# Two-layer transformer trunk with pooling, grouped-query and latent attention, gated FFN

A Trainium2 kernel in Tile, and a series of changes to it. Each change is traced through the code, then its result is given.

The kernel runs `L = 2` layers over 512 tokens and 1024 features: a windowed pooling branch, a grouped-query branch and a latent-attention branch, each scaled by a gate, then an output projection and a gated feed-forward block. Weights arrive as one stream of pieces: `w_dma` loads transfers on `SY`, `w_split` cuts each piece into a high and a low float32r half in the six-slot `hlp` pool, and `wnext` hands the halves to `mm3`, which issues three matmuls into a PSUM bank. Scalar and Vector drain the banks, Pool works only on SBUF, and blocks are transposed by a Vector transpose plus a round trip through DRAM. A build-time `Clock` with keys (`done`, `need`, `chain`) decides the order in which instructions are traced and, through `pick` and `soonest`, which engine or bank some steps use. Data dependences and tile slots then order the engines through semaphores that the framework inserts.

## The inputs

The reference program's inputs, by name, type and shape:

~~~text
x: float32 [1, 512, 1024]
attn_norm_g: float32 [2, 1024]
w_in: float32 [2, 1024, 4768]
mla_q_norm_g: float32 [2, 256]
mla_w_uq: float32 [2, 256, 768]
mla_kv_norm_g: float32 [2, 128]
mla_w_ukv: float32 [2, 128, 1024]
mla_q_head_g: float32 [2, 96]
mla_k_head_g: float32 [2, 96]
gqa_q_head_g: float32 [2, 64]
gqa_k_head_g: float32 [2, 64]
pool_w: float32 [2, 4, 128, 128]
pool_scale: float32 [2, 512]
w_branch_mla: float32 [2, 512, 1024]
w_branch_gqa: float32 [2, 512, 1024]
w_branch_pool: float32 [2, 512, 1024]
w_out: float32 [2, 1024, 1024]
ffn_norm_g: float32 [2, 1024]
ffn_w_up: float32 [2, 1024, 5632]
ffn_conv_w: float32 [2, 3, 5632]
ffn_conv_b: float32 [2, 5632]
ffn_w_down: float32 [2, 2816, 1024]
~~~

## The kernel

This version passes the check below. Parts that the changes do not touch are left out, as marked.

~~~python
import heapq
from contextlib import ExitStack
import numpy as np
import concourse.bass as bass
import concourse.tile as tile
from concourse import mybir
from concourse._compat import with_exitstack
F32 = mybir.dt.float32
F32R = mybir.dt.float32r
I32 = mybir.dt.int32
AF = mybir.ActivationFunctionType
ALU = mybir.AluOpType
AX = mybir.AxisListType
PSUM = bass.MemoryType.PSUM
P = 128
T = 512
D = 1024
KC = D // P
L = 2
EPS = 1e-6
GRID_W = 64
D_FF = 2816
FC = D_FF // P
WINDOWS = (2, 4, 8, 16)
SLOT = 512
NSLOT = 47
WIDE = 528
NWIDE = 5
RAW = 3
EXTRA = (("q", 2, (2, 5)), ("n", 2, (6, 7)), ("v", 1, (1, 3)))
SOONER = {1: 3 * KC, 0: 6 * KC}
LAG = {2: 1, 1: 4, 0: 8}
PRO = 0.47
PRE_A = 16
PRE_B = 8
LA = 3
END = object()
OUT_ORDER = [(0, 0), (1, 0), (0, 1), (1, 1)] + [(m, h) for m in range(2, KC) for h in range(2)]
RSQRT_BITS = 1597463007.0
SLACK = 35
PLAN = {"gqa": (-4.2, -1.0, -0.2, 0.0, 0.65, 2.411, 4.57, 32.003),
        "mla": (-6.2, -2.9, -1.0, 0.1, 0.64, 1.678, 1.82, 35.5)}
D_ROW, D_OUT, D_IN, D_LAT = 3.4, 3.2, 4.0, 6.0
D_FREE, D_SUM = 0.8, 2.0
REST = 0.4
W_BIAS = 2.54
C_BIAS = 0.2
PRM_AG, PRM_FG, PRM_PS, PRM_CQ, PRM_CKV = 0, 8, 16, 20, 22
PRM_W0 = 23
PRM_W1 = PRM_W0 + 2 * FC
PRM_W2 = PRM_W1 + 2 * FC
PRM_B = PRM_W2 + 2 * FC
PRM_MQ = PRM_B + 2 * FC
NPRM = PRM_MQ + 2
C_ID, C_CG, C_SG, C_CM, C_SM, C_EDGE, C_GRP, C_SEL = 0, 128, 384, 640, 768, 896, 960, 1088
NCST = C_SEL + 16
def _order(br):
    r, lag = [], LAG[br]
    for m in range(KC + lag):
        r += [(k, pos.index(m)) for k, b, pos in EXTRA if b == br and m in pos]
        if m < KC:
            r.append(("g", m))
        if m >= lag:
            r.append(("b", m - lag))
    return r
WIDTHS = {"g": [T, T], "b": [T], "q": [384, 384], "n": [256], "v": [256]}
UNITS = {"g": KC, "b": 4, "q": 4, "n": 2, "v": 2}
def _widths():
    r = [384] * KC + [T] * 8 + [T] * KC + [288] * 4 + [T] + [288] * 4
    for br in (2, 1, 0):
        late = []
        for k, _ in _order(br):
            if k in "nv":
                late = WIDTHS[k]
            else:
                r += WIDTHS[k][:1] + late + WIDTHS[k][1:]
                late = []
    return r + [T] * (2 * KC) + [T] * (4 * FC) + [T] * (2 * FC)
def _stream():
    pieces, slots = [], []
    for wd in _widths() * L:
        if len(slots) <= KC or slots[-1] + wd > 1024:
            slots.append(0)
        pieces.append((len(slots) - 1, slots[-1], wd))
        slots[-1] += wd
    return pieces, slots
class Filler:
    def __init__(self, gen, total):
        self.gen, self.total, self.done = gen, total, 0
    def step(self):
# ... lines 91 to 98 left out
    def finish(self):
        self.upto(self.total)
        for _ in self.gen:
            raise AssertionError("more units than said")
class Clock:
    SEM = 0.15
    def __init__(self):
        self.now, self.n, self.heap, self.busy = 0.0, 0, [], False
        self.fin, self.free, self.ready = 0.0, {}, {}
        self.source = self.last = None
    def at(self, dt, fn):
        heapq.heappush(self.heap, (self.now + dt, self.n, fn))
        self.n += 1
    def took(self, engine, cost):
# ... lines 113 to 115 left out
        self.fin = max(self.fin, self.free[engine])
    def pop(self):
        t, _, fn = heapq.heappop(self.heap)
        keep, self.now = self.now, t
        busy, self.busy = self.busy, True
        self.fin = t
        fn()
        self.busy = busy
        self.now = keep
# ... lines 125 to 130 left out
    def done(self, *key):
        self.ready[key] = self.fin + self.SEM
    def need(self, *keys):
        for k in keys:
            while k not in self.ready:
                self.pop()
            self.to(self.ready[k])
    def has(self, *keys):
        return all(self.ready.get(k, 1e9) <= self.now for k in keys)
    def chain(self, *steps, after=0.2):
        def go(n, source=None):
            if n == len(steps):
                return
            keys, fn = steps[n] if isinstance(steps[n], tuple) else ((), steps[n])
            late = [self.ready.get(k, self.now + 0.5) for k in keys]
            if late and max(late) > self.now:
                self.at(max(late) - self.now, lambda: go(n))
                return
            self.fin, self.source, self.last = self.now, source, None
            fn()
            source, self.source = self.last, None
            self.at(max(0.0, self.fin - self.now), lambda: go(n + 1, source))
        self.at(after, lambda: go(0))
# ... lines 154 to 156 left out
class Engine:
    TABLE = {AF.Exp: 2, AF.Tanh: 2, AF.Silu: 3}
    def __init__(self, ck, eng, kind):
        self.ck, self.eng, self.kind, self.table = ck, eng, kind, 0
    def _count(self, ap, per, fixed):
# ... lines 162 to 165 left out
    def activation(self, out, in_, func, **k):
        t = self.TABLE.get(func)
        if t and t != self.table and not (t == 2 and func is AF.Tanh and self.table == 3):
            self.table = t
            self.ck.took(self.kind, 1.28)
        self._count(out, 0.00084, 0.09 + 0.09 * (len(k) > 0))
        return self.eng.activation(out, in_, func, **k)
    def _two(self, out, *a):
        self._count(out, *((0.14, 0.1) if ALU.pow in a else (0.002145, 0.127) if self.kind == "Pool" else (0.00105, 0.07)))
    def tensor_tensor(self, out, *a):
        self._two(out, *a)
        return self.eng.tensor_tensor(out, *a)
    def scalar_tensor_tensor(self, out, *a):
        self._two(out)
        return self.eng.scalar_tensor_tensor(out, *a)
    def tensor_reduce(self, out, in_, *a, **k):
        self._two(in_)
        return self.eng.tensor_reduce(out, in_, *a, **k)
    def tensor_scalar(self, out, *a):
        self._count(out, *((0.0043, 0.2) if self.kind == "Pool" else (0.00055, 0.07)))
        return self.eng.tensor_scalar(out, *a)
# ... lines 187 to 192 left out
    def transpose(self, out, in_):
        self._two(out)
        return self.eng.transpose(out, in_)
    def memset(self, out, v):
        self._count(out, 0.0003, 0.06)
        return self.eng.memset(out, v)
@with_exitstack
def trunk(ctx: ExitStack, tc: tile.TileContext, x, w, prm, gb, cst, out):
# ... lines 201 to 204 left out
    V, A, G = Engine(ck, nc.vector, "DVE"), Engine(ck, nc.scalar, "ACT"), Engine(ck, nc.gpsimd, "Pool")
    PE, SY = nc.tensor, nc.sync
    cp = ctx.enter_context(tc.tile_pool(name="cp", bufs=1))
    rawp = ctx.enter_context(tc.tile_pool(name="rawp", bufs=RAW))
    hlp = ctx.enter_context(tc.tile_pool(name="hlp", bufs=LA + 3))
    sp = ctx.enter_context(tc.tile_pool(name="sp", bufs=NSLOT))
    wp = ctx.enter_context(tc.tile_pool(name="wp", bufs=NWIDE))
    sm = ctx.enter_context(tc.tile_pool(name="sm", bufs=2))
    pp = ctx.enter_context(tc.tile_pool(name="pp", bufs=1, space=PSUM))
    dp = ctx.enter_context(tc.tile_pool(name="dp", bufs=1, space=bass.MemoryType.DRAM))
    uid = [0]
    def slot(name, dt=F32):
        uid[0] += 1
        t = sp.tile([P, SLOT], dt, tag="s", name=f"{name}_{uid[0]}")
        return t
    def wide(name):
        uid[0] += 1
        return wp.tile([P, WIDE], F32, tag="w", name=f"{name}_{uid[0]}")
    def small(name, shape, dt=F32, bufs=2):
        uid[0] += 1
        t = sm.tile(shape, dt, tag=name, name=f"{name}_{uid[0]}", bufs=bufs)
# ... lines 226 to 228 left out
    def ps(tag):
        while not banks[tag]:
            ck.pop()
        ck.to(heapq.heappop(banks[tag]))
        uid[0] += 1
        t = pp.tile([P, T], F32, tag=tag, name=f"ps_{tag}_{uid[0]}", bufs=nbank[tag])
        return t
    def soonest(*tags):
# ... lines 237 to 239 left out
        return min(tags, key=lambda t: banks[t][0])
    def free(tag):
        heapq.heappush(banks[tag], ck.fin + ck.SEM)
    def f(ap):
        return ap.bitcast(F32)
    pieces, swidth = _stream()
    soff = np.concatenate([[0], np.cumsum(swidth)]) * P
    st = {"dma": 0, "split": 0, "use": 0}
    raws, halves = {}, {}
    def w_dma():
        i = st["dma"]
        t = slot("raw") if i < KC else rawp.tile([P, 1024], F32, tag="raw", name=f"raw{i}")
        SY.dma_start(t[:, :swidth[i]], w[int(soff[i]):int(soff[i + 1])].rearrange("(p c) -> p c", p=P))
        raws[i] = t
        st["dma"] += 1
    def w_split():
        j = st["split"]
        sl, off, wd = pieces[j]
        while st["dma"] <= sl:
            w_dma()
        r = raws[sl][:, off:off + wd]
        hi = hlp.tile([P, T], F32R, tag="wh", name=f"wh{j}")
        lo = hlp.tile([P, T], F32R, tag="wl", name=f"wl{j}")
        ck.fin = ck.now
        if j == 0:
            V.tensor_copy(hi[:, :wd], r)
        else:
            A.activation(hi[:, :wd], r, AF.Copy)
        e = V if j < KC + 3 else pick(W_BIAS, ck.fin + ck.SEM)
        ck.free[e.kind] = max(ck.free.get(e.kind, 0.0), ck.fin + ck.SEM)
        e.tensor_tensor(lo[:, :wd], r, f(hi[:, :wd]), ALU.subtract)
        done("w", j)
        if j + 1 == len(pieces) or pieces[j + 1][0] > sl:
            at(max(0.0, ck.free[e.kind] - ck.now) + D_FREE, lambda: w_upto(sl + 1 + RAW))
        halves[j] = (hi, lo)
        st["split"] += 1
    def pick(bias, t=0.0):
        t = max(t, ck.now)
        dve, pool = (max(t, ck.free.get(e, 0.0)) for e in ("DVE", "Pool"))
        return V if dve + 0.61 + bias < pool + 1.18 else G
    def w_upto(n):
        while st["dma"] < min(len(swidth), n):
            w_dma()
    def w_ahead(j):
        while st["split"] <= min(j, len(pieces) - 1):
            w_split()
    def wnext():
        j = st["use"]
        w_ahead(j + LA if j > LA else j)
        st["use"] += 1
        need(("w", j))
        return halves.pop(j)
    def mm(o, lhsT, rhs, start, stop):
        PE.matmul(o, lhsT=lhsT, rhs=rhs, start=start, stop=stop)
        ck.to(ck.now + max(0.107, rhs.shape[-1] / 2370.0))
    def turn(o, src):
        PE.transpose(o, src, ident)
        ck.to(ck.now + 0.107)
    def mm3(o, lh, ll, rh, rl, start, stop):
        mm(o, lh, rh, start, False)
        mm(o, lh, rl, False, False)
        mm(o, ll, rh, False, stop)
    XM = cp.tile([P, KC, T], F32, tag="XM", name="XM")
    HH = cp.tile([P, KC, T], F32R, tag="HH", name="HH")
    HL = cp.tile([P, KC, T], F32R, tag="HL", name="HL")
    unit = cp.tile([P, P], F32R, tag="unit", name="unit")
    C = cp.tile([P, NCST], F32, tag="C", name="C")
    xsp = dp.tile([KC, P, T], F32, tag="xsp", name="xsp")
    ident = C[:, C_ID:C_ID + P]
    mhalf = cp.tile([P, 1], F32, tag="mhalf", name="mhalf")
    eps = cp.tile([P, 1], F32, tag="eps", name="eps")
    mask = cp.tile([P, 1], F32, tag="mask", name="mask")
    MQ, MK = [[cp.tile([P, 4, 4, 96], F32, tag=f"{n}{g}", name=f"{n}{g}") for g in range(2)] for n in ("MQ", "MK")]
    prms = []
    for l in range(L):
        t = cp.tile([P, NPRM], F32, tag=f"prm{l}", name=f"prm{l}")
        prms.append(t)
    def split(hi, lo, src, scale=None, eng=None):
        steps = []
        if scale is None:
            steps.append(lambda: A.activation(hi, src, AF.Copy))
            steps.append(lambda: (eng or V).tensor_tensor(lo, src, f(hi), ALU.subtract))
        else:
            steps.append(lambda: A.activation(hi, src, AF.Copy, scale=scale))
            steps.append(lambda: V.scalar_tensor_tensor(lo, src, scale, f(hi), ALU.mult, ALU.subtract))
        return steps
    def norm_steps(gen, kc, g, sq):
        xk = XM[:, kc, :]
        hh, hl = HH[:, kc, :], HL[:, kc, :]
# ... lines 329 to 336 left out
        def add():
            if kc > 0:
                G.tensor_tensor(sq[:, :T], sq[:, :T], t[:, :T], ALU.add)
            done("sq", gen, kc)
        return [hi, lo, add]
    def rsqrt_steps(a, n, key, eng=None):
        if n == 8:
            return [lambda: G.tensor_tensor(a, a, bc(mhalf, [P, 8]), ALU.pow), lambda: done(*key)]
        y = small("y0", [P, 32])[:, :n]
        t = small("yt", [P, 32])[:, :n]
        def newton(to):
            if eng:
                eng.tensor_tensor(t, y, a, ALU.mult)
                eng.tensor_tensor(t, t, y, ALU.mult)
                eng.tensor_scalar(t, t, -0.5, 1.5, ALU.mult, ALU.add)
                eng.tensor_tensor(to, t, y, ALU.mult)
                return
            V.tensor_tensor(t, y, a, ALU.mult)
            V.scalar_tensor_tensor(t, t, -0.5, y, ALU.mult, ALU.mult)
            V.scalar_tensor_tensor(to, t, 1.5, y, ALU.add, ALU.mult)
        def guess():
            V.tensor_scalar(y.bitcast(I32), a.bitcast(I32), -0.5, RSQRT_BITS, ALU.mult, ALU.add)
        def go():
            guess()
            for to in (y, y, a):
                newton(to)
        if eng:
            return [guess, *[lambda to=to: newton(to) for to in (y, y, a)], lambda: done(*key)]
        return [go, lambda: done(*key)]
    def norm_begin(gen, sq):
        t, part = slot("sqT"), small("prt", [P, 16])
        parts[gen] = part
        chain(([("sq", gen, kc) for kc in range(KC)], lambda: V.transpose(t[:, :T], sq[:, :T])),
              lambda: V.tensor_reduce(part, t[:, :T].rearrange("p (j r) -> p j r", r=32), AX.X, ALU.add),
              lambda: done("prt", gen), after=0.0)
    def norm_finish(gen, out, force=False):
        if gen not in parts or not (force or ck.ready.get(("prt", gen), 1e9) + D_SUM <= ck.now):
            return
        need(("prt", gen))
        s2 = ps("S")
        mm(s2[:, :16], C[:, C_GRP:C_GRP + P], parts.pop(gen), True, True)
        a, a4 = small("fac", [P, 16]), small("fac4", [P, 16])
        rt, rbc = out["rt"], out["rbc"] = small("rt", [P, 4]), slot("rbc")
        def mean():
            V.tensor_scalar(a, s2[:, :16], 1.0 / D, EPS, ALU.mult, ALU.add)
            free("S")
        def tokens():
            V.tensor_tensor(a4, a, C[:, C_SEL:C_SEL + 16], ALU.mult)
            V.tensor_reduce(rt, a4.rearrange("p (b g) -> p b g", g=4), AX.X, ALU.add)
            done("rt", gen)
        def rows():
            V.transpose(rbc[:, :T].rearrange("p (j r) -> p j r", r=32), bc(a.unsqueeze(2), [P, 16, 32]))
            done("rbc", gen)
        chain(mean, lambda: G.tensor_tensor(a, a, bc(mhalf, [P, 16]), ALU.pow), tokens, rows, after=0.3)
    def copy(out, in_, psum=True, bias=C_BIAS):
        n = 1
        for d in out.shape[1:]:
# ... lines 394 to 401 left out
    def bc(ap, shape):
        return ap.to_broadcast(shape)
    def rope_steps(dst, src, cs, sn, shape, half, eng2, eng=None):
        hold = []
        def parts():
            t2 = slot("rp2")
            n = 1
            for s in shape[1:]:
                n *= s
            lead = {3: "p (a b) -> p a b", 4: "p (c a b) -> p c a b"}[len(shape)]
            t2v = t2[:, :n].rearrange(lead, **dict(zip("ba" if len(shape) == 4 else "b", (shape[-1], shape[-2]))))
            hold.append(t2v)
            one, two = (Ellipsis, slice(0, half)), (Ellipsis, slice(half, 2 * half))
            eng2.tensor_tensor(t2v[one], src[two], sn[one], ALU.mult)
            eng2.tensor_tensor(t2v[two], src[one], sn[two], ALU.mult)
            if dst is not src:
                eng2.tensor_tensor(dst, src, cs, ALU.mult)
        def add():
            if dst is src:
                V.tensor_tensor(dst, src, cs, ALU.mult)
            (eng or eng2).tensor_tensor(dst, dst, hold[0], ALU.add)
        return [parts, add]
    def layer(l, sq, xsrc):
        pr = prms[l]
        G1, G2 = 2 * l, 2 * l + 1
        def col(i):
            return pr[:, i:i + 1]
# ... lines 429 to 449 left out
        if l:
            at(8.0, tables)
        else:
            chain(([("rt", G1)], tables), after=20.0)
        def tok_major(banks, wd, between=None):
            for kc in range(KC):
                if between and kc == 4:
                    between()
                wh, wl = wnext()
                need(("H", G1, kc))
                if st["use"] == 1:
                    for n, (x_, w_) in enumerate(((HH, wh), (HL, wh), (HH, wl))):
                        for b in range(4):
                            mm(banks[b][:, :wd], x_[:, kc, b * P:b * P + P], w_[:, :wd], n == 0, False)
                    continue
                for b in range(4):
                    bs = slice(b * P, b * P + P)
                    mm3(banks[b][:, :wd], HH[:, kc, bs], HL[:, kc, bs], wh[:, :wd], wl[:, :wd],
                        kc == 0, kc == KC - 1)
        def feat_major(acc, gen):
            for kc in range(KC):
                if kc:
                    yield
                if kc % 4 == 0:
                    wh, wl = wnext()
                need(("H", gen, kc))
                ws = slice((kc % 4) * P, (kc % 4) * P + P)
                mm3(acc, wh[:, ws], wl[:, ws], HH[:, kc, :], HL[:, kc, :], kc == 0, kc == KC - 1)
        def run(gen):
            for _ in gen:
                pass
# ... lines 481 to 485 left out
        def rtok(b):
            return nrm["rt"][:, b:b + 1]
# ... lines 488 to 490 left out
        def lat_evac(b):
            A.activation(mx[b][:, :384], latb[b][:, :384], AF.Copy, scale=rtok(b))
            free(ltags[b])
            j = slot("junk")
            A.activation(j[:, 0:256], mx[b][:, 0:256], AF.Square, accum_out=ssc[:, b, 0:1])
            A.activation(j[:, 256:384], mx[b][:, 256:384], AF.Square, accum_out=ssc[:, b, 1:2])
        def lat_mean():
            for c0, n in ((0, 256), (1, 128)):
                V.tensor_scalar(ssc[:, :, c0:c0 + 1], ssc[:, :, c0:c0 + 1], 1.0 / n, EPS, ALU.mult, ALU.add)
        def lat_norm(b):
            A.activation(mx[b][:, 0:256], mx[b][:, 0:256], AF.Copy, scale=ssc[:, b, 0:1])
            A.activation(mx[b][:, 256:384], mx[b][:, 256:384], AF.Copy, scale=ssc[:, b, 1:2])
            done("lat", l, b)
        def latents():
            chain(*[([("rt", G1)], lambda b=b: lat_evac(b)) for b in range(4)], lat_mean,
                  *rsqrt_steps(ssc.rearrange("p a b -> p (a b)"), 8, ("ssc", l)),
                  *[lambda b=b: lat_norm(b) for b in range(4)])
        latents()
        mixed = {}
        def pool_steps(g, acc, tag):
            p = wide("pp")
            wins, tail = [], []
            rng = {16: {2: (1, 527), 4: (2, 526), 8: (4, 524), 16: (8, 520)},
                   8: {2: (5, 523), 4: (6, 522), 8: (8, 520)},
                   4: {2: (7, 521), 4: (8, 520)}, 2: {2: (8, 520)}}[WINDOWS[g]]
            def evac():
                V.memset(p[:, 0:8], 0.0)
                V.memset(p[:, 520:528], 0.0)
                V.tensor_tensor(p[:, 8:520], acc, nrm["rbc"][:, :T], ALU.mult)
                free(tag)
                wins.append(p)
            def window(step):
                c0, c1 = rng[step]
                nx = wide("win")
                q = step // 4
                i0, i1 = ((c0 - 1, c1 - 1), (c0, c1)) if step == 2 else ((c0 - q, c1 - q), (c0 + q, c1 + q))
                (G if g >= 2 else V).tensor_tensor(nx[:, c0:c1], wins[-1][:, i0[0]:i0[1]], wins[-1][:, i1[0]:i1[1]],
                                                   ALU.add)
                wins.append(nx)
            def mix():
                cur, e0 = wins[-1], C_EDGE + 16 * g
                V.tensor_tensor(cur[:, 8:16], cur[:, 8:16], C[:, e0:e0 + 8], ALU.mult)
                V.tensor_tensor(cur[:, 512:520], cur[:, 512:520], C[:, e0 + 8:e0 + 16], ALU.mult)
                V.scalar_tensor_tensor(cur[:, 8:520], cur[:, 8:520], 1.0 / WINDOWS[g], p[:, 8:520],
                                       ALU.mult, ALU.subtract)
                mh, ml = slot("mxh", F32R), slot("mxl", F32R)
                m = cur[:, 8:520]
                mixed[g] = (mh, ml)
                tail.extend(split(mh[:, :T], ml[:, :T], m) + [lambda: done("mix", l, g)])
                chain(*tail, after=ck.fin - ck.now)
            st_ = [([("rbc", G1)], evac)]
            step = 2
            while step <= WINDOWS[g]:
                st_.append(lambda step=step: window(step))
                step *= 2
            return st_ + [mix]
        ptags = ("AV", "AV", "mi", "S")
        for g in range(4):
            acc = ps(ptags[g])
            for n, _ in enumerate(feat_major(acc, G1)):
                norm_finish(G1, nrm, g == 1 and n == 7)
            chain(*pool_steps(g, acc, ptags[g]))
        lat = [(slot("cth", F32R), slot("ctl", F32R)) for _ in range(3)]
        def lat_turn():
            d = dp.tile([4, P, 384], F32, tag=f"dl{l}", name=f"dl{l}")
            trs, tos = [], []
            def turn_block(b):
                trs.append(slot("tr"))
                V.transpose(trs[b][:, :384], mx[b][:, :384])
            def put(b):
                SY.dma_start(d[b], trs[b][:, :384])
                ck.fin = ck.now + (D_OUT if b == 3 else 0.1)
            def get(j):
                to = slot("tf")
                src = d.rearrange("b (i f) (c t) -> c f (b i) t", i=4, t=32)
                for c in range(4):
                    SY.dma_start(to[32 * c:32 * c + 32, :T].rearrange("f (g t) -> f g t", t=32), src[4 * j + c])
                chain(*split(lat[j][0][:, :T], lat[j][1][:, :T], to[:, :T], col(PRM_CQ + j)),
                      lambda: done("latT", l, j), after=D_LAT)
                ck.fin = ck.now + 1.5
            steps = []
            for b in range(4):
                steps += [([("lat", l, b)], lambda b=b: turn_block(b)), lambda b=b: put(b)]
            chain(*steps, *[lambda j=j: get(j) for j in (2, 0, 1)], after=0.1)
        chain(([("lat", l, 0)], lat_turn))
        qtags = ("AV", "AV", "mi", "ST")
        gqb = [ps(t) for t in qtags]
        VG, KAB = [], []
        vg0 = small("vg0", [P, 4, 2])
        for b in range(4):
            v = slot("vg", F32R)
            VG.append((v[:, 0:256].rearrange("p (h f) -> p h f", f=P), vg0[:, b]))
        for j in range(2):
            KAB.append((slot("ka", F32R), slot("kb", F32R)))
        def set_ones():
            for vh, _ in VG:
                V.memset(f(vh[:, :, 64:65]), 1.0)
            for _, kb in KAB:
                V.memset(f(kb[64:65, :T]), 1.0)
        at(14.0, set_ones)
        tok_major(gqb, T)
        gqo = [slot("gqr") for _ in range(4)]
        def gq_square(b):
            j = slot("gqs")
            A.activation(j[:, :T], gqb[b], AF.Square, scale=rtok(b))
            def sums():
                V.tensor_reduce(ssr[:, 8 * b:8 * b + 8], j[:, :T].rearrange("p (h f) -> p h f", f=64),
                                AX.X, ALU.add)
                done("gqs", l, b)
            chain(([("rop", l, min(b + 1, 3))], sums), after=ck.fin - ck.now + 0.1)
        def gq_rope(b):
            q, o = (t.rearrange("p (h f) -> p h f", f=64) for t in (gqb[b], gqo[b][:, :T]))
            cs = bc(tabs[0][:, None, 64 * b:64 * b + 64], [P, 8, 64])
            sn = bc(tabs[0][:, None, 256 + 64 * b:320 + 64 * b], [P, 8, 64])
            parts, add = rope_steps(o, q, cs, sn, [P, 8, 64], 32, V, G)
            parts()
            free(qtags[b])
            done("rop", l, b)
            chain(add, lambda: done("gqr", l, b), after=ck.fin - ck.now)
        def gq_mean():
            V.scalar_tensor_tensor(ssr[:, 0:32], ssr[:, 0:32], 1.0 / 64, bc(eps, [P, 32]), ALU.mult, ALU.add)
        def gq_token():
            s_ = ssr[:, 0:32].rearrange("p (b h) -> p b h", b=4)
            V.tensor_tensor(s_, s_, bc(nrm["rt"].unsqueeze(2), [P, 4, 8]), ALU.mult)
        def gq_norm(b):
            o = gqo[b][:, :T].rearrange("p (h f) -> p h f", f=64)
# ... lines 617 to 645 left out
        def heads(t):
            return t[:, :T].rearrange("p (b h f) -> p b h f", b=4, h=2)
        def gk_square():
            A.activation(kj[:, :T], gkn[:, :T], AF.Square)
# ... lines 650 to 689 left out
        def gates(br, okey, odst, mode):
            hold = {}
            def gate(m):
                tag = "AV" if br == 2 and m < 2 else "acc"
                acc = ps(tag)
                yield from feat_major(acc, G1)
                t = hold[m] = slot("gt")
                def logits():
                    V.tensor_tensor(t[:, :T], acc, nrm["rbc"][:, :T], ALU.mult)
                    free(tag)
                chain(([("rbc", G1)], logits), lambda: A.activation(t[:, :T], t[:, :T], AF.Tanh, scale=0.5))
            def branch(m):
                acc = ps("acc")
                wh, wl = wnext()
                for kc in range(4):
                    if kc:
                        yield
                    need((okey, l, kc))
                    ws = slice(kc * P, kc * P + P)
                    oh, ol = odst[kc]
                    mm3(acc, wh[:, ws], wl[:, ws], oh[:, :T], ol[:, :T], kc == 0, kc == 3)
                t = hold.pop(m)
                def product():
                    dst = XM[:, m, :] if mode == "first" else t[:, :T]
                    V.scalar_tensor_tensor(dst, t[:, :T], 1.0, acc, ALU.add, ALU.mult)
                    free("acc")
                def add():
                    (V if mode == "last" else G).tensor_tensor(XM[:, m, :], XM[:, m, :], t[:, :T], ALU.add)
                def fin():
                    SY.dma_start(XM[:, m, :], xsrc[m])
                    done("mrg", l, m)
                if mode == "first":
                    chain(product)
                elif mode == "add":
                    chain(product, add)
                else:
                    mh, ml = slot("mgh", F32R), slot("mgl", F32R)
                    merged[m] = (mh, ml)
                    chain(product, add, *split(mh[:, :T], ml[:, :T], XM[:, m, :]), fin)
            extra, tick, when = None, 0, None
            for k, m in _order(br):
                if k in mla_make:
                    extra, tick, when = mla_make[k](m), 0, k
                    continue
                work = branch(m) if k == "b" else gate(m)
                more, first = True, tick
                while more:
                    n = tick - first
                    if extra and (tick % 2 == 0 if when == "q" else k == "g" and n in ((2, 6) if when == "n" else (3,))):
                        if next(extra, END) is END:
                            extra = None
                        yield
                    tick += 1
                    more = next(work, END) is not END
                    yield
        mla_make = {}
        VM = {}
        vm0 = small("vm0", [P, 4, 8])
# ... lines 748 to 751 left out
        def rotary():
            G.tensor_tensor(kj_, krt, krt, ALU.mult)
# ... lines 754 to 770 left out
        def q_out(g, b, acc):
            j = slot("mqs")
            def copies():
                copy(MQ[g][:, b].rearrange("p h f -> p (h f)"), acc[:, :384])
                free("acc")
            def sums():
                V.tensor_reduce(ss[:, 0, g, b], j[:, :384].rearrange("p (h f) -> p h f", f=96), AX.X, ALU.add)
                done("ssq", l, g, b)
            chain(copies, lambda: A.activation(j[:, :384], MQ[g][:, b].rearrange("p h f -> p (h f)"), AF.Square), sums)
        def q_norm(g):
# ... lines 781 to 783 left out
            r2 = slot("rp2")[:, :T].rearrange("p (b h f) -> p b h f", b=4, h=4)
            def scale(p):
                bs = slice(2 * p, 2 * p + 2)
                G.tensor_tensor(q[:, bs], q[:, bs], bc(ss[:, 0, g, bs].unsqueeze(3), [P, 2, 4, 96]), ALU.mult)
            def part(o, i):
                G.tensor_tensor(r2[:, :, :, o:o + 16], qr[:, :, :, i:i + 16], bc(sn[:, :, :, o:o + 16], [P, 4, 4, 16]),
                                ALU.mult)
# ... lines 791 to 793 left out
        def make_n(g):
# ... lines 795 to 811 left out
            chain(by_keys, after=2.0)
            def sums():
                for i in range(2):
                    G.tensor_tensor(ss[:, 1, i], ss[:, 1, i], bc(kss.unsqueeze(2), [P, 4, 4]), ALU.add)
                G.tensor_scalar(ss[:, 1], ss[:, 1], 1.0 / 96, EPS, ALU.mult, ALU.add)
            chain(([("krr", l), *[("ssn", l, i, p) for i in range(2) for p in range(2)]], sums),
                  *rsqrt_steps(ss[:, 1].rearrange("p g b c -> p (g b c)"), 32, ("ssm", l), G),
                  *[z for i in range(2) for z in k_norm(i)])
        def two_blocks(acc, lh, ll, wh, wl, p):
            for b in (2 * p, 2 * p + 1):
                bs, os = slice(b * P, b * P + P), slice((b % 2) * 256, (b % 2) * 256 + 256)
                mm3(acc[:, os], lh[:, bs], ll[:, bs], wh[:, :256], wl[:, :256], True, True)
        def n_out(g, p, acc):
            j = slot("mns")
            bs = slice(2 * p, 2 * p + 2)
            def copies():
                copy(MK[g][:, bs, :, 0:64], acc.rearrange("p (b h f) -> p b h f", b=2, h=4))
                free("acc")
            def sums():
                V.tensor_reduce(ss[:, 1, g, bs], j[:, :T].rearrange("p (b h f) -> p b h f", b=2, h=4), AX.X, ALU.add)
                done("ssn", l, g, p)
# ... lines 833 to 878 left out
        def block_turn(what, h, srcs, n):
            tr, to = slot("tr"), slot("tf")
            turned[what, h] = to
            d = dp.tile([P, P * n], F32, tag=f"d{what}{l}{h}", name=f"d{what}{l}{h}")
            o = tr[:, :P * n].rearrange("p (j b t) -> p b j t", j=n, b=4)
            def turn_blocks():
                for b0, nb, src in srcs:
                    V.transpose(o[:, b0:b0 + nb], src.rearrange("p b (j f) -> p b j f", f=32))
            def put():
                SY.dma_start(d, tr[:, :P * n])
                ck.fin = ck.now + D_OUT
            def get():
                for j in range(n):
                    SY.dma_start(to[32 * j:32 * j + 32, :T].rearrange("f (i c) -> f i c", i=4),
                                 d.rearrange("(i f) (j c) -> j f i c", i=4, j=n)[j])
                ck.fin = ck.now + D_IN
                done(what, l, h)
# ... lines 896 to 900 left out
        def attention(kind, fill, okey, odst):
# ... lines 902 to 904 left out
            def key(*k):
                return (kind, l) + k
# ... lines 907 to 934 left out
                    def hi(qa=qa, own=own):
                        A.activation(qa[own, :T], tp[own], AF.Copy)
# ... lines 937 to 1001 left out
                def ex():
                    A.activation(sc, sc, AF.Exp)
# ... lines 1004 to 1044 left out
            def o_out(h):
# ... lines 1046 to 1050 left out
                def in_order(o, src):
                    if not gqa or h > 1:
                        o = o.rearrange("p (b i t) -> p i b t", b=4, i=4)
                        src = src.rearrange("p (i b t) -> p i b t", b=4, i=4)
                    A.activation(o, src, AF.Copy)
                def copies():
                    in_order(sums[js, :T], s["av"][64:128])
                    in_order(raw[js, :T], s["av"][0:64])
                    free("AV")
                def add():
                    if h == 7:
                        V.scalar_tensor_tensor(raw[:, :T], sums[:, :T], mask, raw[:, :T], ALU.mult, ALU.add)
                        return
                    for j in (0, 64):
                        G.memset(sums[j:j + 1, :T], 0.0)
                    G.tensor_tensor(raw[:, :T], raw[:, :T], sums[:, :T], ALU.add)
                steps = [copies]
                if h % 2 == 1:
                    oh, ol = slot("oh", F32R), slot("ol", F32R)
                    odst[h // 2] = (oh, ol)
                    turned, inv = slot("otr"), small("oinv", [P, 16])
                    steps += [lambda: V.transpose(turned[:, :T], sums[:, :T]),
                              lambda: V.reciprocal(inv, turned[:, :T].rearrange("p (b f) -> p b f", f=32)[:, :, 0])]
                    steps += [add, lambda: (A.activation(inv[32:64], inv[0:32], AF.Copy),
                                            A.activation(inv[96:128], inv[64:96], AF.Copy))]
                    steps += [lambda: V.transpose(sums[:, :T].rearrange("p (b f) -> p b f", f=32),
                                                  bc(inv.unsqueeze(2), [P, 16, 32]))]
                    steps += [lambda: (V if h == 7 else G).tensor_tensor(raw[:, :T], raw[:, :T], sums[:, :T], ALU.mult),
# ... lines 1079 to 1093 left out
            def stretch(p):
                return p if p > 0 else PRO * p
# ... lines 1096 to 1116 left out
            for pos, fn, args in plan:
                target = f0 + (fill.total - f0) * min(1.0, (stretch(pos) - stretch(first)) / (end - stretch(first)))
                fill.upto(target)
                while fill.done < target + SLACK and waiting(fn, *args) and fill.step():
                    pass
                fn(*args)
            fill.finish()
        ogqa, omla = {}, {}
        def units(br):
            return sum(UNITS[k] for k, _ in _order(br))
        rest = {br: Filler(gates(br, *a), units(br)) for br, a in ((1, ("og", ogqa, "add")), (0, ("om", omla, "last")))}
        def beside(now, br):
            yield from now
            for _ in range(SOONER[br]):
# ... lines 1131 to 1151 left out
        fb.upto(PRE_B)
        while not ck.has(("tq", l, 0)) and fb.step():
            pass
        attention("mla", fb, "om", omla)
        rest[0].finish()
        sq = slot("sq")
        tags = ("acc", "ST", "AV", "mi", "S")
        accs = {}
        for m, part in OUT_ORDER:
            tag = tags[m % 3]
            acc = accs[m] = accs.pop(m, None) or ps(tag)
            wh, wl = wnext()
            for kc in range(4 * part, 4 * part + 4):
                need(("mrg", l, kc))
                ws = slice((kc % 4) * P, (kc % 4) * P + P)
                mm3(acc, wh[:, ws], wl[:, ws], merged[kc][0][:, :T], merged[kc][1][:, :T], kc == 0, kc == KC - 1)
            if part == 0:
                continue
            def resid(m=m, acc=acc, tag=tag):
                V.scalar_tensor_tensor(XM[:, m, :], acc, 0.5, XM[:, m, :], ALU.mult, ALU.add)
                free(tag)
            chain(resid, *norm_steps(G2, m, col(PRM_FG + m), sq))
        act = {}
        gated = {}
        fin = {}
        def up_evac(c, part, acc, tag):
            ci = c + part * FC
            u, a = slot("u"), slot("a")
            def scale():
                V.tensor_tensor(u[:, :T], acc, fin["rbc"][:, :T], ALU.mult)
                free(tag)
# ... lines 1183 to 1190 left out
            if part == 0:
                def gate():
                    A.activation(a[:, :T], a[:, :T], AF.Silu)
                    gated[c] = a
                    done("gate", l, c)
# ... lines 1196 to 1199 left out
                def prod():
                    V.tensor_tensor(a[:, :T], a[:, :T], gated.pop(c)[:, :T], ALU.mult)
# ... lines 1202 to 1217 left out
        two = [ps(t) for t in ("mi", "S")] if last else None
        def half(n, kc, wh, wl):
            ts = slice(256 * n, 256 * n + 256)
            mm3(two[n][:, :256], wh, wl, act[kc][0][:, ts], act[kc][1][:, ts], kc == 0, kc == FC - 1)
# ... lines 1222 to 1248 left out
            def resid(m=m, acc=acc, tag=tag):
                V.tensor_tensor(XM[:, m, :], acc, XM[:, m, :], ALU.add)
                free(tag)
                SY.dma_start(out[m] if last else xsp[m], XM[:, m, :])
# ... lines 1253 to 1260 left out
    ones = slot("ones", F32R)[:, :P]
    V.memset(f(ones), 1.0)
    V.memset(warm, 0.0)
    A.activation(warm, warm, AF.Exp)
    V.memset(mhalf, -0.5)
    V.memset(eps, EPS)
    V.memset(mask, 1.0)
    for j in (0, 64):
        V.memset(mask[j:j + 1], 0.0)
    G.memset(f(unit), 0.0)
    G.memset(f(unit[:, 0:1]), 1.0)
    idle = ps("mi")
    for _ in range(8):
        PE.matmul(idle, lhsT=ones, rhs=ones[:, None, :].to_broadcast([P, 4, P]), start=True, stop=True)
    free("mi")
    for kc in range(KC):
        SY.dma_start(XM[:, kc, :], x[kc])
        w_dma()
    SY.dma_start(C, cst)
    SY.dma_start(prms[0][:, PRM_W0:], prm[0][:, PRM_W0:])
# ... lines 1281 to 1300 left out
    assert st["use"] == len(pieces), st
def _blocks(wm, kcs):
    n = wm.shape[1]
    return wm.reshape(kcs, P, n).transpose(1, 0, 2).reshape(P, kcs * n)
def _cut(a):
    return [a[:, c:c + T] for c in range(0, a.shape[1], T)]
def _pack_weights(i):
    res = []
    for l in range(L):
        cq, ckv, kr, gq, gk, gv, pool, gate = np.split(
            i["w_in"][l], np.cumsum([256, 128, 32, 512, 128, 128, 512]), axis=1)
        def rows(*parts):
            wm = np.concatenate(parts, axis=1)
            return [wm[kc * P:kc * P + P] for kc in range(KC)]
        res += rows(cq, ckv)
        for g in range(4):
            res += _cut(_blocks(pool[:, g * P:g * P + P], KC))
        res += rows(gq)
        res += rows(gk, gv, kr)
        res.insert(len(res) - 4, i["pool_w"][l].transpose(1, 0, 2).reshape(P, T))
        uq, ukv = i["mla_w_uq"][l], i["mla_w_ukv"][l].reshape(P, 8, P)
        wb = (i["w_branch_mla"][l], i["w_branch_gqa"][l], i["w_branch_pool"][l])
        late = []
        for br in (2, 1, 0):
            for k, m in _order(br):
                c = slice(m * P, m * P + P)
                if k == "g":
                    a, b = _cut(_blocks(gate[:, br * D:(br + 1) * D][:, c], KC))
                    res += [a] + late + [b]
                    late = []
                elif k == "b":
                    res += _cut(_blocks(wb[br][:, c], 4))
                elif k == "q":
                    res += [uq[kc * P:kc * P + P, m * 384:m * 384 + 384] for kc in range(2)]
                else:
                    c = slice(0, 64) if k == "n" else slice(64, P)
                    late = [ukv[:, 4 * m:4 * m + 4, c].reshape(P, 256)]
        for m, part in OUT_ORDER:
            res.append(_cut(_blocks(i["w_out"][l][:, m * P:m * P + P], KC))[part])
        up = i["ffn_w_up"][l]
        for c in range(FC):
            for o in (0, D_FF):
                res += _cut(_blocks(up[:, o + c * P:o + c * P + P], KC))
        dn = i["ffn_w_down"][l]
        res += _cut(np.concatenate([_blocks(dn[:, m * P:m * P + P], FC) for m in range(KC)], axis=1))
    pieces, swidth = _stream()
    assert [a.shape[1] for a in res] == [wd for _, _, wd in pieces]
    slots = [[] for _ in swidth]
    for (sl, _, _), a in zip(pieces, res):
        slots[sl].append(a)
    return np.concatenate([np.concatenate(a, axis=1).reshape(-1) for a in slots])
def _pack_params(i):
    def cols(v):
        return v.reshape(L, -1, P).transpose(0, 2, 1)
    def ones_after(v):
        return np.concatenate([v[:, :64], np.ones((L, 64), np.float32)], axis=1)
# ... lines 1357 to 1374 left out
    def tok(a):
        return a.astype(np.float32).reshape(4, P, rot).transpose(1, 0, 2).reshape(P, 4 * rot)
# ... lines 1377 to 1391 left out
def kernel(**inputs):
# ... lines 1393 to 1404 left out
    aps = {n: nc.dram_tensor(n, a.shape, mybir.dt.from_np(a.dtype), kind="ExternalInput").ap()
           for n, a in arrays.items()}
    aps["out"] = nc.dram_tensor("out", (KC, P, T), F32, kind="ExternalOutput").ap()
# ... lines 1408 to 1413 left out
~~~

## The check

Each version is built for the chip and then run in the instruction-level simulator with its race detector on. The run must end, and the outputs must be finite and agree with the reference within bounds. A version can fail by a data race (a PSUM bank conflict among them), a semaphore race, a deadlock, NaN or inf, wrong values, a read of memory that it has not written, or a refusal by the build. The simulator fills memory that was never written with NaN and refuses most reads of bytes that still belong to an earlier tile. Tile gives a tile its slot at its first write; tiles of one tag take their slots in the order in which the code first writes them, while other ready work may be reordered; a deadlock over slots is found when the kernel is built.

## Change 1, to the kernel above

~~~diff
--- before.py
+++ after.py
@@ -255,8 +255,6 @@
     def w_split():
         j = st["split"]
         sl, off, wd = pieces[j]
-        while st["dma"] <= sl:
-            w_dma()
         r = raws[sl][:, off:off + wd]
         hi = hlp.tile([P, T], F32R, tag="wh", name=f"wh{j}")
         lo = hlp.tile([P, T], F32R, tag="wl", name=f"wl{j}")
@@ -269,19 +267,20 @@
         ck.free[e.kind] = max(ck.free.get(e.kind, 0.0), ck.fin + ck.SEM)
         e.tensor_tensor(lo[:, :wd], r, f(hi[:, :wd]), ALU.subtract)
         done("w", j)
-        if j + 1 == len(pieces) or pieces[j + 1][0] > sl:
-            at(max(0.0, ck.free[e.kind] - ck.now) + D_FREE, lambda: w_upto(sl + 1 + RAW))
         halves[j] = (hi, lo)
         st["split"] += 1
     def pick(bias, t=0.0):
         t = max(t, ck.now)
         dve, pool = (max(t, ck.free.get(e, 0.0)) for e in ("DVE", "Pool"))
         return V if dve + 0.61 + bias < pool + 1.18 else G
-    def w_upto(n):
-        while st["dma"] < min(len(swidth), n):
-            w_dma()
     def w_ahead(j):
-        while st["split"] <= min(j, len(pieces) - 1):
+        while True:
+            sj = st["split"]
+            done = pieces[sj][0] if sj < len(pieces) else len(swidth)
+            while st["dma"] < min(len(swidth), done + RAW):
+                w_dma()
+            if sj > min(j, len(pieces) - 1):
+                return
             w_split()
     def wnext():
         j = st["use"]
~~~

The change drops `w_upto` and the timed refill queued by `w_split`, and has `w_ahead` issue weight DMAs before each split, up to `RAW` transfers counted from the next piece's transfer. Two things are to be checked: whether every `rawp` tile is refilled only after all splits reading its previous contents, and whether no DMA queued on `SY` waits for work that depends on a later one.

`w_ahead` sets `done = pieces[sj][0]`, the transfer of the first unsplit piece, and calls `w_dma` while `st["dma"] < min(len(swidth), done + RAW)`. With `RAW = 3` the highest transfer it issues is `done + 2`. Transfers below `KC` live in `slot("raw")`. From 8 on `rawp` has three slots, so transfer `done + 2` inherits the slot of `done - 1`. Every piece of `done - 1` comes before `sj`, so its split instructions are already traced, and the refill waits for them. `w_split` finds `raws[sl]`, because `sl` equals `done` and that transfer has been issued.

A weight DMA on `SY` therefore waits for splits of a transfer three lower. Such a split needs its own transfer and an `hlp` slot. `hlp` has `LA + 3`, that is 6, slots and `wnext` splits up to `j + LA`, so the slot of piece `j + 3` was held by an earlier piece. That piece's matmuls read lower-numbered transfers and operands loaded by DMAs traced before. Every such wait on `SY` points backwards in the queue, so no circle forms.

Verdict: it passes the check.

Result: the version passed the check.

## Change 2, on top of change 1

~~~diff
--- before.py
+++ after.py
@@ -31,17 +31,17 @@
 SOONER = {1: 3 * KC, 0: 6 * KC}
 LAG = {2: 1, 1: 4, 0: 8}
 PRO = 0.47
+MID = 5
 PRE_A = 16
 PRE_B = 8
 LA = 3
 END = object()
-OUT_ORDER = [(0, 0), (1, 0), (0, 1), (1, 1)] + [(m, h) for m in range(2, KC) for h in range(2)]
 RSQRT_BITS = 1597463007.0
 SLACK = 35
 PLAN = {"gqa": (-4.2, -1.0, -0.2, 0.0, 0.65, 2.411, 4.57, 32.003),
         "mla": (-6.2, -2.9, -1.0, 0.1, 0.64, 1.678, 1.82, 35.5)}
 D_ROW, D_OUT, D_IN, D_LAT = 3.4, 3.2, 4.0, 6.0
-D_FREE, D_SUM = 0.8, 2.0
+D_SUM = 2.0
 REST = 0.4
 W_BIAS = 2.54
 C_BIAS = 0.2
@@ -66,7 +66,7 @@
 WIDTHS = {"g": [T, T], "b": [T], "q": [384, 384], "n": [256], "v": [256]}
 UNITS = {"g": KC, "b": 4, "q": 4, "n": 2, "v": 2}
 def _widths():
-    r = [384] * KC + [T] * 8 + [T] * KC + [288] * 4 + [T] + [288] * 4
+    r = [384] * KC + [T] * 8 + [T] * KC + [288] * MID + [T] + [288] * (KC - MID)
     for br in (2, 1, 0):
         late = []
         for k, _ in _order(br):
@@ -307,7 +307,6 @@
     ident = C[:, C_ID:C_ID + P]
     mhalf = cp.tile([P, 1], F32, tag="mhalf", name="mhalf")
     eps = cp.tile([P, 1], F32, tag="eps", name="eps")
-    mask = cp.tile([P, 1], F32, tag="mask", name="mask")
     MQ, MK = [[cp.tile([P, 4, 4, 96], F32, tag=f"{n}{g}", name=f"{n}{g}") for g in range(2)] for n in ("MQ", "MK")]
     prms = []
     for l in range(L):
@@ -452,7 +451,7 @@
             chain(([("rt", G1)], tables), after=20.0)
         def tok_major(banks, wd, between=None):
             for kc in range(KC):
-                if between and kc == 4:
+                if between and kc == MID:
                     between()
                 wh, wl = wnext()
                 need(("H", G1, kc))
@@ -596,7 +595,7 @@
                 V.tensor_reduce(ssr[:, 8 * b:8 * b + 8], j[:, :T].rearrange("p (h f) -> p h f", f=64),
                                 AX.X, ALU.add)
                 done("gqs", l, b)
-            chain(([("rop", l, min(b + 1, 3))], sums), after=ck.fin - ck.now + 0.1)
+            chain(sums, after=ck.fin - ck.now + 0.1)
         def gq_rope(b):
             q, o = (t.rearrange("p (h f) -> p h f", f=64) for t in (gqb[b], gqo[b][:, :T]))
             cs = bc(tabs[0][:, None, 64 * b:64 * b + 64], [P, 8, 64])
@@ -604,7 +603,6 @@
             parts, add = rope_steps(o, q, cs, sn, [P, 8, 64], 32, V, G)
             parts()
             free(qtags[b])
-            done("rop", l, b)
             chain(add, lambda: done("gqr", l, b), after=ck.fin - ck.now)
         def gq_mean():
             V.scalar_tensor_tensor(ssr[:, 0:32], ssr[:, 0:32], 1.0 / 64, bc(eps, [P, 32]), ALU.mult, ALU.add)
@@ -1057,12 +1055,9 @@
                     in_order(raw[js, :T], s["av"][0:64])
                     free("AV")
                 def add():
-                    if h == 7:
-                        V.scalar_tensor_tensor(raw[:, :T], sums[:, :T], mask, raw[:, :T], ALU.mult, ALU.add)
-                        return
                     for j in (0, 64):
                         G.memset(sums[j:j + 1, :T], 0.0)
-                    G.tensor_tensor(raw[:, :T], raw[:, :T], sums[:, :T], ALU.add)
+                    (V if h == 7 else G).tensor_tensor(raw[:, :T], raw[:, :T], sums[:, :T], ALU.add)
                 steps = [copies]
                 if h % 2 == 1:
                     oh, ol = slot("oh", F32R), slot("ol", F32R)
@@ -1155,17 +1150,15 @@
         rest[0].finish()
         sq = slot("sq")
         tags = ("acc", "ST", "AV", "mi", "S")
-        accs = {}
-        for m, part in OUT_ORDER:
+        for m in range(KC):
             tag = tags[m % 3]
-            acc = accs[m] = accs.pop(m, None) or ps(tag)
-            wh, wl = wnext()
-            for kc in range(4 * part, 4 * part + 4):
+            acc = ps(tag)
+            for kc in range(KC):
+                if kc % 4 == 0:
+                    wh, wl = wnext()
                 need(("mrg", l, kc))
                 ws = slice((kc % 4) * P, (kc % 4) * P + P)
                 mm3(acc, wh[:, ws], wl[:, ws], merged[kc][0][:, :T], merged[kc][1][:, :T], kc == 0, kc == KC - 1)
-            if part == 0:
-                continue
             def resid(m=m, acc=acc, tag=tag):
                 V.scalar_tensor_tensor(XM[:, m, :], acc, 0.5, XM[:, m, :], ALU.mult, ALU.add)
                 free(tag)
@@ -1263,9 +1256,6 @@
     A.activation(warm, warm, AF.Exp)
     V.memset(mhalf, -0.5)
     V.memset(eps, EPS)
-    V.memset(mask, 1.0)
-    for j in (0, 64):
-        V.memset(mask[j:j + 1], 0.0)
     G.memset(f(unit), 0.0)
     G.memset(f(unit[:, 0:1]), 1.0)
     idle = ps("mi")
@@ -1316,7 +1306,7 @@
             res += _cut(_blocks(pool[:, g * P:g * P + P], KC))
         res += rows(gq)
         res += rows(gk, gv, kr)
-        res.insert(len(res) - 4, i["pool_w"][l].transpose(1, 0, 2).reshape(P, T))
+        res.insert(len(res) - KC + MID, i["pool_w"][l].transpose(1, 0, 2).reshape(P, T))
         uq, ukv = i["mla_w_uq"][l], i["mla_w_ukv"][l].reshape(P, 8, P)
         wb = (i["w_branch_mla"][l], i["w_branch_gqa"][l], i["w_branch_pool"][l])
         late = []
@@ -1334,8 +1324,8 @@
                 else:
                     c = slice(0, 64) if k == "n" else slice(64, P)
                     late = [ukv[:, 4 * m:4 * m + 4, c].reshape(P, 256)]
-        for m, part in OUT_ORDER:
-            res.append(_cut(_blocks(i["w_out"][l][:, m * P:m * P + P], KC))[part])
+        for m in range(KC):
+            res += _cut(_blocks(i["w_out"][l][:, m * P:m * P + P], KC))
         up = i["ffn_w_up"][l]
         for c in range(FC):
             for o in (0, D_FF):
~~~

The change moves the `pool_w` piece to `MID`, runs the output projection one `m` at a time, zeroes `sums` rows by memset for every head pair, and drops `mask` and the `rop` wait. Two things are to be checked: whether `_widths`, `_pack_weights` and the `wnext` calls agree on piece order, and whether rows 0 and 64 of `sums` are cleared after `turned` reads them and before the addition.

`tok_major` draws one piece per `kc` and calls `between` when `kc == MID`, after five draws. `_widths` holds `[288] * MID + [T] + [288] * (KC - MID)`, and `_pack_weights` inserts `pool_w` at `len(res) - KC + MID`, behind five of the eight `rows(gk, gv, kr)`. All three make it the sixth of nine pieces. The output projection draws at `kc` 0 and 4 of each `m`; `_pack_weights` appends two 512-wide halves per `m`, and `_widths` holds `[T] * (2 * KC)`. The orders agree.

For odd `h` the chain traces `copies`, `V.transpose(turned[:, :T], sums[:, :T])`, the reciprocal and then `add`. The memsets of rows 0 and 64 overwrite bytes that the transpose reads, so they wait for it. The addition reads those rows, so it waits for the memsets, also at `h == 7`, where Pool clears and Vector adds. Zeroed rows add what a zero in `mask` added. Both uses of `rop` disappear together, and `sums` in `gq_square` still reads the `j` that the activation writes.

Verdict: it passes the check.

Result: the version passed the check.

## Change 3, on top of change 2

~~~diff
--- before.py
+++ after.py
@@ -27,11 +27,10 @@
 WIDE = 528
 NWIDE = 5
 RAW = 3
-EXTRA = (("q", 2, (2, 5)), ("n", 2, (6, 7)), ("v", 1, (1, 3)))
+EXTRA = (("q", 2, (2, 5)), ("n", 2, (6, 7)), ("v", 1, (2, 5)))
 SOONER = {1: 3 * KC, 0: 6 * KC}
 LAG = {2: 1, 1: 4, 0: 8}
 PRO = 0.47
-MID = 5
 PRE_A = 16
 PRE_B = 8
 LA = 3
@@ -41,7 +40,6 @@
 PLAN = {"gqa": (-4.2, -1.0, -0.2, 0.0, 0.65, 2.411, 4.57, 32.003),
         "mla": (-6.2, -2.9, -1.0, 0.1, 0.64, 1.678, 1.82, 35.5)}
 D_ROW, D_OUT, D_IN, D_LAT = 3.4, 3.2, 4.0, 6.0
-D_SUM = 2.0
 REST = 0.4
 W_BIAS = 2.54
 C_BIAS = 0.2
@@ -66,15 +64,10 @@
 WIDTHS = {"g": [T, T], "b": [T], "q": [384, 384], "n": [256], "v": [256]}
 UNITS = {"g": KC, "b": 4, "q": 4, "n": 2, "v": 2}
 def _widths():
-    r = [384] * KC + [T] * 8 + [T] * KC + [288] * MID + [T] + [288] * (KC - MID)
+    r = [384] * KC + [T] * 8 + [T] * KC + [288] * 4 + [T] + [288] * 4
     for br in (2, 1, 0):
-        late = []
         for k, _ in _order(br):
-            if k in "nv":
-                late = WIDTHS[k]
-            else:
-                r += WIDTHS[k][:1] + late + WIDTHS[k][1:]
-                late = []
+            r += WIDTHS[k]
     return r + [T] * (2 * KC) + [T] * (4 * FC) + [T] * (2 * FC)
 def _stream():
     pieces, slots = [], []
@@ -368,7 +361,7 @@
               lambda: V.tensor_reduce(part, t[:, :T].rearrange("p (j r) -> p j r", r=32), AX.X, ALU.add),
               lambda: done("prt", gen), after=0.0)
     def norm_finish(gen, out, force=False):
-        if gen not in parts or not (force or ck.ready.get(("prt", gen), 1e9) + D_SUM <= ck.now):
+        if gen not in parts or not (force or ck.has(("prt", gen))):
             return
         need(("prt", gen))
         s2 = ps("S")
@@ -451,7 +444,7 @@
             chain(([("rt", G1)], tables), after=20.0)
         def tok_major(banks, wd, between=None):
             for kc in range(KC):
-                if between and kc == MID:
+                if between and kc == 4:
                     between()
                 wh, wl = wnext()
                 need(("H", G1, kc))
@@ -495,14 +488,14 @@
         def lat_mean():
             for c0, n in ((0, 256), (1, 128)):
                 V.tensor_scalar(ssc[:, :, c0:c0 + 1], ssc[:, :, c0:c0 + 1], 1.0 / n, EPS, ALU.mult, ALU.add)
-        def lat_norm(b):
-            A.activation(mx[b][:, 0:256], mx[b][:, 0:256], AF.Copy, scale=ssc[:, b, 0:1])
-            A.activation(mx[b][:, 256:384], mx[b][:, 256:384], AF.Copy, scale=ssc[:, b, 1:2])
-            done("lat", l, b)
+        def lat_norm():
+            for b in range(4):
+                V.tensor_scalar(mx[b][:, 0:256], mx[b][:, 0:256], ssc[:, b, 0:1], None, ALU.mult)
+                V.tensor_scalar(mx[b][:, 256:384], mx[b][:, 256:384], ssc[:, b, 1:2], None, ALU.mult)
+            done("lat", l)
         def latents():
             chain(*[([("rt", G1)], lambda b=b: lat_evac(b)) for b in range(4)], lat_mean,
-                  *rsqrt_steps(ssc.rearrange("p a b -> p (a b)"), 8, ("ssc", l)),
-                  *[lambda b=b: lat_norm(b) for b in range(4)])
+                  *rsqrt_steps(ssc.rearrange("p a b -> p (a b)"), 8, ("ssc", l)), lat_norm)
         latents()
         mixed = {}
         def pool_steps(g, acc, tag):
@@ -546,7 +539,7 @@
         for g in range(4):
             acc = ps(ptags[g])
             for n, _ in enumerate(feat_major(acc, G1)):
-                norm_finish(G1, nrm, g == 1 and n == 7)
+                norm_finish(G1, nrm, g == 1 and n == 6)
             chain(*pool_steps(g, acc, ptags[g]))
         lat = [(slot("cth", F32R), slot("ctl", F32R)) for _ in range(3)]
         def lat_turn():
@@ -568,9 +561,9 @@
                 ck.fin = ck.now + 1.5
             steps = []
             for b in range(4):
-                steps += [([("lat", l, b)], lambda b=b: turn_block(b)), lambda b=b: put(b)]
+                steps += [lambda b=b: turn_block(b), lambda b=b: put(b)]
             chain(*steps, *[lambda j=j: get(j) for j in (2, 0, 1)], after=0.1)
-        chain(([("lat", l, 0)], lat_turn))
+        chain(([("lat", l)], lat_turn))
         qtags = ("AV", "AV", "mi", "ST")
         gqb = [ps(t) for t in qtags]
         VG, KAB = [], []
@@ -723,16 +716,15 @@
                     mh, ml = slot("mgh", F32R), slot("mgl", F32R)
                     merged[m] = (mh, ml)
                     chain(product, add, *split(mh[:, :T], ml[:, :T], XM[:, m, :]), fin)
-            extra, tick, when = None, 0, None
+            extra, tick, gap = None, 0, 2
             for k, m in _order(br):
                 if k in mla_make:
-                    extra, tick, when = mla_make[k](m), 0, k
+                    extra, tick, gap = mla_make[k](m), 0, 2 if k == "q" else 4
                     continue
                 work = branch(m) if k == "b" else gate(m)
-                more, first = True, tick
+                more = True
                 while more:
-                    n = tick - first
-                    if extra and (tick % 2 == 0 if when == "q" else k == "g" and n in ((2, 6) if when == "n" else (3,))):
+                    if extra and tick % gap == 0:
                         if next(extra, END) is END:
                             extra = None
                         yield
@@ -1306,24 +1298,21 @@
             res += _cut(_blocks(pool[:, g * P:g * P + P], KC))
         res += rows(gq)
         res += rows(gk, gv, kr)
-        res.insert(len(res) - KC + MID, i["pool_w"][l].transpose(1, 0, 2).reshape(P, T))
+        res.insert(len(res) - 4, i["pool_w"][l].transpose(1, 0, 2).reshape(P, T))
         uq, ukv = i["mla_w_uq"][l], i["mla_w_ukv"][l].reshape(P, 8, P)
         wb = (i["w_branch_mla"][l], i["w_branch_gqa"][l], i["w_branch_pool"][l])
-        late = []
         for br in (2, 1, 0):
             for k, m in _order(br):
                 c = slice(m * P, m * P + P)
                 if k == "g":
-                    a, b = _cut(_blocks(gate[:, br * D:(br + 1) * D][:, c], KC))
-                    res += [a] + late + [b]
-                    late = []
+                    res += _cut(_blocks(gate[:, br * D:(br + 1) * D][:, c], KC))
                 elif k == "b":
                     res += _cut(_blocks(wb[br][:, c], 4))
                 elif k == "q":
                     res += [uq[kc * P:kc * P + P, m * 384:m * 384 + 384] for kc in range(2)]
                 else:
                     c = slice(0, 64) if k == "n" else slice(64, P)
-                    late = [ukv[:, 4 * m:4 * m + 4, c].reshape(P, 256)]
+                    res.append(ukv[:, 4 * m:4 * m + 4, c].reshape(P, 256))
         for m in range(KC):
             res += _cut(_blocks(i["w_out"][l][:, m * P:m * P + P], KC))
         up = i["ffn_w_up"][l]
~~~

The change places `n` and `v` weights before their gate, paces their steps by `gap`, moves `v`, restores the middle position, normalises latents on Vector under one key, and retimes `norm_finish`. Two things are to be checked: whether `wnext` draws pieces in the order `_widths` and `_pack_weights` lay down, and whether every wait on `lat` names a key that `lat_norm` sets after writing all of `mx`.

`_widths` and `_pack_weights` emit an `n` or `v` piece, 256 wide, straight before its gate's two 512-wide pieces. In `gates` that entry sets `tick` to 0 and `gap` to 4, and `tick % gap == 0` is tested ahead of `next(work, END)`. The first step therefore draws the 256-wide piece at tick 0, and the gate then draws its first half. The second step falls at tick 4, before the fifth gate unit draws the other half at `kc` 4. `q` has gap 2 and also starts at tick 0, ahead of its gate. `pool_w` sits behind four rows in `_widths`, `_pack_weights` and `tok_major`. Draw order equals packed order.

`lat_norm` runs `b` 0 to 3, writes columns 0:256 and 256:384 of each `mx[b]`, and then calls `done("lat", l)`. `lat_turn` waits on `("lat", l)`, and its inner steps carry no key, so every transpose is traced after all eight writes. `feat_major` yields seven times, so `n == 6` is reached at `g == 1`, before `g` 3 asks for bank `S`.

Verdict: it passes the check.

Result: the version passed the check.

## Change 4, on top of change 2

~~~diff
--- before.py
+++ after.py
@@ -27,7 +27,7 @@
 WIDE = 528
 NWIDE = 5
 RAW = 3
-EXTRA = (("q", 2, (2, 5)), ("n", 2, (6, 7)), ("v", 1, (1, 3)))
+EXTRA = (("q", 2, (2, 5)), ("n", 2, (6, 7)), ("v", 1, (2, 5)))
 SOONER = {1: 3 * KC, 0: 6 * KC}
 LAG = {2: 1, 1: 4, 0: 8}
 PRO = 0.47
@@ -68,13 +68,8 @@
 def _widths():
     r = [384] * KC + [T] * 8 + [T] * KC + [288] * MID + [T] + [288] * (KC - MID)
     for br in (2, 1, 0):
-        late = []
         for k, _ in _order(br):
-            if k in "nv":
-                late = WIDTHS[k]
-            else:
-                r += WIDTHS[k][:1] + late + WIDTHS[k][1:]
-                late = []
+            r += WIDTHS[k]
     return r + [T] * (2 * KC) + [T] * (4 * FC) + [T] * (2 * FC)
 def _stream():
     pieces, slots = [], []
@@ -1309,21 +1304,18 @@
         res.insert(len(res) - KC + MID, i["pool_w"][l].transpose(1, 0, 2).reshape(P, T))
         uq, ukv = i["mla_w_uq"][l], i["mla_w_ukv"][l].reshape(P, 8, P)
         wb = (i["w_branch_mla"][l], i["w_branch_gqa"][l], i["w_branch_pool"][l])
-        late = []
         for br in (2, 1, 0):
             for k, m in _order(br):
                 c = slice(m * P, m * P + P)
                 if k == "g":
-                    a, b = _cut(_blocks(gate[:, br * D:(br + 1) * D][:, c], KC))
-                    res += [a] + late + [b]
-                    late = []
+                    res += _cut(_blocks(gate[:, br * D:(br + 1) * D][:, c], KC))
                 elif k == "b":
                     res += _cut(_blocks(wb[br][:, c], 4))
                 elif k == "q":
                     res += [uq[kc * P:kc * P + P, m * 384:m * 384 + 384] for kc in range(2)]
                 else:
                     c = slice(0, 64) if k == "n" else slice(64, P)
-                    late = [ukv[:, 4 * m:4 * m + 4, c].reshape(P, 256)]
+                    res.append(ukv[:, 4 * m:4 * m + 4, c].reshape(P, 256))
         for m in range(KC):
             res += _cut(_blocks(i["w_out"][l][:, m * P:m * P + P], KC))
         up = i["ffn_w_up"][l]
~~~

The change moves the `v` entries of `EXTRA` to positions 2 and 5, and makes `_widths` and `_pack_weights` emit `n` and `v` pieces directly in `_order`. Two things are to be checked: whether the steps that `gates` takes from `extra` call `wnext` in the packed order, and whether each `v` piece's `hlp` tiles remain valid until its last matmul without a circular wait.

`_widths` and `_pack_weights` now put the first `n` piece, 256 wide, directly ahead of gate 6's two 512-wide pieces in branch 2. `gates` keeps its pacing: with `when == "n"` the extra steps run at `n in (2, 6)` of the gate. At `n` 0 `next(work, END)` enters `feat_major`, whose `kc` 0 calls `wnext`, so the gate receives the 256-wide piece. `w_split` wrote only `hi[:, :wd]`, columns 0 to 255. `kc` 0 and 1 read columns 0:256, which hold the wrong weights. `kc` 2 reads `wh[:, 256:384]`, which this tile never wrote.

`hlp` has 6 slots, and the piece six earlier is branch block 3, counting back over block 4, gate 5's halves and the two `q` pieces. It was 512 wide, so those columns still hold its bytes, and the read at `kc` 2 is refused.

The `v` pieces are stepped at `n` 3 of gates 2 and 5 in branch 1, also behind a gate's first draw, so they hold the same fault. Branch 2 runs earlier and meets it first. On a chip the gate would multiply by wrong weights.

Verdict: it reads memory that it has not written, or goes out of bounds.

Result: the version read memory that it had not written, or went out of bounds.

~~~text
RuntimeError: Attempt to read data for sbuf tensor wh54_1600 (id: 313) accessed memory that's potentially conflicting with
  - wh48_1394 (line 254, id: 274)
~~~
